# A change to a kernel

A Trainium2 kernel in raw Bass. Each change is traced through the code before it is run; then its result is given, and at the end why.

## The inputs

From the reference program:

~~~python
D_MODEL = 2048
BATCH = 1
SEQ = 256
DEPTH = 1
PLE_DIM = 256
ATTN_WIDTH = D_MODEL // 2
CONV_WIDTH = D_MODEL - ATTN_WIDTH
HEAD_DIM = 64
N_Q_HEADS = ATTN_WIDTH // HEAD_DIM
N_KV_HEADS = 4
GQA_GROUP = N_Q_HEADS // N_KV_HEADS
KV_WIDTH = N_KV_HEADS * HEAD_DIM
WINDOW = 128
BLOCK = 128
ROT_DIM = HEAD_DIM // 4
ROPE_THETA = 500000.0
CONV_K = 3
CONV_GROUPS = 16
EPS = 1e-6
NEG_INF = -1e30
SEG_WIDTHS = (ATTN_WIDTH, KV_WIDTH, KV_WIDTH, ATTN_WIDTH,
              CONV_WIDTH, CONV_WIDTH, CONV_WIDTH, CONV_WIDTH)
IN_WIDTH = sum(SEG_WIDTHS)
SPLITS = [int(v) for v in np.cumsum(SEG_WIDTHS)[:-1]]
RNN_WIDTH = D_MODEL
RNN_BLOCKS = 16
CONV_WIDTH_2 = 4
RG_C = 8.0
N_HEADS = 16
HEAD_DIM_2 = D_MODEL // N_HEADS
KV_RANK = 512
IDX_HEADS = 16
IDX_DIM = 64
TOPK_MAX = 256
Q_BLOCK = 128
PEER_HEADS = 8
PEER_KEYS = 128
PEER_EXPERTS = PEER_KEYS * PEER_KEYS
PEER_QDIM = 256
PEER_TOPK = 16
PEER_CHUNK = 128
IN_WIDTH_2 = sum(SPLITS_2)
_drawn_inputs = setup_inputs
def setup_inputs(seed=0):
    out = dict(first_inputs(seed))
    for name, value in second_inputs(seed + 1).items():
        if name != "x":
            out[name + "_2"] = value
    return out
def setup_inputs(seed=0):
    import zlib
    import numpy as np
    out = dict(_drawn_inputs(seed))
    spreads = {}
    factors = {'q_norm_gain': 8.0,
     'k_norm_gain': 7.057,
     'attn_sinks': 53.744,
     'ple_gate_norm_gain': 4.661,
     'b_ple_gate': 6.616,
     'ple_norm_gain': 2.919,
     'rg_ba_2': 19.215,
     'rg_bx_2': 11.25,
     'kv_norm_g_2': 3.786,
     'idx_ln_g_2': 2.86,
     'idx_ln_b_2': 4.422,
     'conv_b_2': 3.045,
     'norm_ffn_g_2': 3.527}
    for name, (base, spread) in spreads.items():
        noise = np.random.default_rng([zlib.crc32(name.encode()), seed]).standard_normal(out[name].shape)
        drawn = base * np.exp(spread * noise) if base else spread * noise
        out[name] = __import__('jax').numpy.asarray(drawn.astype(out[name].dtype))
    for name, factor in factors.items():
        out[name] = (out[name] * factor).astype(out[name].dtype)
    return out
~~~

## The kernel

This version passes the check below. Parts that the changes do not touch are left out, as marked.

~~~python
from contextlib import ExitStack, contextmanager
import numpy as np
import concourse.bass as bass
from concourse import mybir
F32 = mybir.dt.float32
F32R = mybir.dt.float32r
U32 = mybir.dt.uint32
ALU = mybir.AluOpType
ACT = mybir.ActivationFunctionType
X_AXIS = mybir.AxisListType.X
P = 128
S = 256
TT = S // P
D = 2048
KT = D // P
UNIT = 1024
SLOTS = 4
EPS = 1e-6
NEG = -1e30
# ... lines 20 to 33 left out
PH, PK = 8, 16
KEYS = 128
NB = KEYS
# ... lines 37 to 43 stand in the diff
    FIRST[_name] = _n
    _n += _count
PAIRS = _n
# ... lines 47 to 49 left out
for _name, _count in [("ident", P), ("iota", P), ("band", TT * 2 * P), ("causal", TT * S), ("cos", TT * HALF),
# ... lines 51 to 63 left out
class Steps:
    def __init__(self, eng, sem):
        self.eng, self.sem, self.n, self.offset = eng, sem, 0, 0
# ... lines 67 to 69 left out
    def wait(self):
        self.eng.wait_ge(self.sem, self.offset + self.n)
    @contextmanager
    def turns(self, i, per, count):
        base = self.n
# ... lines 75 to 79 left out
def build(nc, stream, x, p_t, rows, consts, params, rg_w, ukv, keys_t, out):
    ctx = ExitStack()
    with ctx:
        def sb(name, shape, dt=F32):
            return ctx.enter_context(nc.sbuf_tensor(name, shape, dt))
        def sem(name):
            return ctx.enter_context(nc.semaphore(name))
        raw = sb("raw", [P, SLOTS, UNIT])
        w_hi = sb("w_hi", [P, SLOTS, UNIT], F32R)
        w_lo = sb("w_lo", [P, SLOTS, UNIT], F32R)
        act_hi = sb("act_hi", [P, KT, S], F32R)
        act_lo = sb("act_lo", [P, KT, S], F32R)
        big = sb("big", [P, NB * S])
        cst = sb("cst", [P, CONST_W])
        par = sb("par", [P, PARAM_W])
        slot_t = sb("slot_t", [P, 3, S])
        hot = sb("hot", [P, 2, 4, P])
# ... lines 97 to 102 stand in the diff
            return cst[:, CONST[name][0]:CONST[name][1]]
        def pa(name):
            return par[:, PARAM[name][0]:PARAM[name][1]]
        ident = c("ident")
        iota = c("iota")
# ... lines 108 to 163 left out
        V12 = at(13312, 2 * PH * TT * PK).rearrange("p (h a t k) -> p h a t k", h=PH, a=2, t=TT)
        I12 = at(13824, 2 * PH * TT * PK).bitcast(U32).rearrange("p (h a t k) -> p h a t k", h=PH, a=2, t=TT)
        CAND = at(14336, TT * PK * PK).rearrange("p (t n) -> p t n", t=TT)
        CV = at(14848, PH * TT * PK).rearrange("p (h t k) -> p h t k", h=PH, t=TT)
        CP = at(15104, PH * TT * PK).bitcast(U32).rearrange("p (h t k) -> p h t k", h=PH, t=TT)
        I12F = at(15360, 2 * PH * TT * PK).rearrange("p (h a t k) -> p h a t k", h=PH, a=2, t=TT)
        CA = at(15872, 2 * SLOT_N * TT).rearrange("p (a n) -> p a n", a=2)
        CAU = at(16384, 2 * SLOT_N * TT).bitcast(U32).rearrange("p (a n) -> p a n", a=2)
        PICK = at(16896, 3 * SLOT_N * TT).rearrange("p (a h t k) -> p a h t k", a=3, h=PH, t=TT)
        PICKT = at(17664, 3 * SLOT_N * TT).rearrange("p (a t h k) -> p a t h k", a=3, h=PH, t=TT)
# ... lines 174 to 180 stand in the diff
        SQ = at(8192, TT * D).rearrange("p (t n) -> p t n", t=TT)
        ss = stat[:, 0:2]
        std = stat[:, 2:4]
# ... lines 184 to 206 left out
        unit_done = sem("unit_done")
# ... lines 208 to 231 left out
        qkvg_taken_s = [sem(f"qkvg_taken_s{n}") for n in range(2)]
        qkvg_taken_v = [sem(f"qkvg_taken_v{n}") for n in range(2)]
# ... lines 234 to 241 left out
        conv_gate_used = sem("conv_gate_used")
        conv_c = sem("conv_c")
        conv_h_used = sem("conv_h_used")
        conv_b_used = sem("conv_b_used")
        staged = sem("staged")
        scored = sem("scored")
# ... lines 248 to 251 left out
        probs_kept = sem("probs_kept")
        mixed = sem("mixed")
        mix_used = sem("mix_used")
        ym_turned = sem("ym_turned")
        added = [sem(f"added{n}") for n in range(2)]
        gate_pre = sem("gate_pre")
        gate_tanh = sem("gate_tanh")
        gated = [sem(f"gated{n}") for n in range(2)]
# ... lines 260 to 269 left out
        qi_scored = sem("qi_scored")
        rel_ready = sem("rel_ready")
        rel_used = sem("rel_used")
        xr_kept = sem("xr_kept")
        xc_ready = sem("xc_ready")
        w_staged = sem("w_staged")
        rg_done = sem("rg_done")
        rg_exp = sem("rg_exp")
        r_ready = sem("r_ready")
        a_ready = sem("a_ready")
        q2_kept = sem("q2_kept")
        th_used = sem("th_used")
# ... lines 282 to 285 left out
        ga_tanh = sem("ga_tanh")
        gr_used = sem("gr_used")
        k_made = sem("k_made")
        v_made = sem("v_made")
        k_kept = sem("k_kept")
        v_kept = sem("v_kept")
        q_staged = sem("q_staged")
        logits_made = sem("logits_made")
        logits_masked = sem("logits_masked")
        max_ready = sem("max_ready")
        p_exp = sem("p_exp")
        p_ready = sem("p_ready")
        p_turned = sem("p_turned")
        p_kept = sem("p_kept")
        y_made = sem("y_made")
        head_mixed = sem("head_mixed")
        pq_kept = [sem(f"pq_kept{n}") for n in range(2)]
        ps_made = [sem(f"ps_made{n}") for n in range(2)]
        ps_kept = [sem(f"ps_kept{n}") for n in range(2)]
        ps_used = [sem(f"ps_used{n}") for n in range(2)]
# ... lines 306 to 308 left out
        picks_turned = sem("picks_turned")
        slots_kept = sem("slots_kept")
        hot_turn = sem("hot_turn")
        hot1 = sem("hot1")
        hot2 = sem("hot2")
# ... lines 314 to 319 stand in the diff
        y_added = sem("y_added")
        fin_squares = sem("fin_squares")
        fin_mean = sem("fin_mean")
        fin_std = sem("fin_std")
        fin_ready = sem("fin_ready")
        def unit_slot(odd, u):
            return 2 * odd + u
        def split_hi(act, pair, half, odd, first=False):
            for u in range(2):
                s = unit_slot(odd, u)
                act.wait_ge(raw_ready[s], 16 * half + 16)
                if not first:
                    act.wait_ge(unit_done, 2 * pair + u - 3)
                act.activation(w_hi[:, s, :], raw[:, s, :], ACT.Copy).then_inc(hi_ready, 1)
        def split_lo(dve, pair, half, odd, first=False):
            for u in range(2):
                s = unit_slot(odd, u)
                dve.wait_ge(hi_ready, 2 * pair + u + 1)
                if not first:
                    dve.wait_ge(unit_done, 2 * pair + u - 3)
                dve.tensor_tensor(w_lo[:, s, :], raw[:, s, :], w_hi[:, s, :].bitcast(F32),
                                  ALU.subtract).then_inc(lo_ready, 1)
        def ahead(split, eng, part, i, per, k):
            base = FIRST[part] + k + 2
# ... lines 344 to 351 stand in the diff
                    k = 8 * u + kk
                    hi = w_hi[:, s, kk * P:(kk + 1) * P]
                    lo = w_lo[:, s, kk * P:(kk + 1) * P]
                    pe.matmul(out_ap, hi, act_hi[:, k, :], start=(k == 0), stop=False)
                    pe.matmul(out_ap, hi, act_lo[:, k, :], start=False, stop=False)
                    mm = pe.matmul(out_ap, lo, act_hi[:, k, :], start=False, stop=(k == KT - 1))
                mm.then_inc(unit_done, 1)
        def tokens_out(pe, part, i, per, k0, outs):
            for uu in range(8):
                pair = pair_of(part, i, per, k0 + uu // 2)
                s = unit_slot((FIRST[part] + k0 + uu // 2) % 2, uu % 2)
                pe.wait_ge(lo_ready, 2 * pair + uu % 2 + 1)
                for kk in range(2):
# ... lines 365 to 367 left out
                    for t in range(TT):
                        a_hi = act_hi[:, k, t * P:(t + 1) * P]
                        a_lo = act_lo[:, k, t * P:(t + 1) * P]
                        pe.matmul(outs[t], a_hi, hi, start=(k == 0), stop=False)
# ... lines 372 to 378 stand in the diff
            def load(n, turn, s):
                sp.dma_start(raw[:, s, :], stream[bass.ds(n, 1), :, :].rearrange("o p n -> (o p) n"))\
# ... lines 381 to 383 left out
            with sp.Fori(1, UNITS // SLOTS) as q:
# ... lines 385 to 394 left out
        def _(pool):
# ... lines 396 to 399 left out
            with pool.Fori(0, TT) as t:
                with pool.Fori(0, KVH) as g:
                    u = t * KVH + g
                    pool.wait_ge(qk_kept, 16)
                    pool.wait_ge(scored, u + 1)
                    pool.tensor_copy(QST, QT[:, bass.ds(2 * g, 2), bass.ds(t * P, P)]).then_inc(staged, 1)
                    pool.tensor_copy(KST, KTP[:, bass.ds(g, 1), bass.ds(t * P, 2 * P)]
                                     .rearrange("p o n -> p (o n)")).then_inc(staged, 1)
            with pool.Fori(0, KT) as j:
                pool.wait_ge(rgw_ready, 16)
                pool.wait_ge(rg_done, j + 1)
                pool.tensor_copy(WST, RGW[:, bass.ds(j, 1), :].rearrange("p o n -> p (o n)")).then_inc(w_staged, 1)
            pool.wait_ge(q2_kept, H2 + 1)
            with pool.Fori(0, H2) as h:
                pool.wait_ge(logits_made, h + 1)
                pool.tensor_copy(QS2, QT2[:, bass.ds(h, 1), :].rearrange("p o n -> p (o n)")).then_inc(q_staged, 1)
            pool.wait_ge(slots_kept, 3)
            with pool.Fori(0, S // 8) as i:
                pool.wait_ge(hot2, i * 8 + 1)
                pool.tensor_copy(idx8, slot_t[:, 1, bass.ds(i * 8, 8)]).then_inc(g_step, 1)
                pool.wait_ge(g_step, i + 1)
                for s in range(8):
                    pool.wait_ge(hot_used[s % 4], i * 2 + s // 4 + 1)
                    pool.sem_inc(hot_turn, 1)
                    pool.tensor_scalar(hot[:, 1, s % 4, :], iota, idx8[:, s:s + 1], None, ALU.is_equal)\
                        .then_inc(hot2, 1)
        @block.scalar
        def _(act):
# ... lines 428 to 447 left out
            act.activation(act_hi[:, 0:2, :].rearrange("p k n -> p (k n)"), PT, ACT.Copy).then_inc(ple_taken, 1)
# ... lines 449 to 452 left out
            for cb in range(4):
                act.wait_ge(unit_done, cb + 1)
                act.activation(E[:, 0, cb * 512:(cb + 1) * 512], banks[2 * cb][:, :], ACT.Copy).then_inc(ple_taken, 1)
# ... lines 456 to 544 left out
            for t in range(TT):
                act.activation(KW[:, t, 0:80], banks[2 + t][:, 0:80], ACT.Copy).then_inc(kw_kept, 1)
# ... lines 547 to 557 left out
            act.activation(KIT, banks[6][:, 0:S], ACT.Copy).then_inc(ckvt_kept, 1)
            with act.Fori(0, IH // 4) as i:
                for n in range(2):
                    ahead(split_hi, act, "qi", i, 2, n)
                    act.wait_ge(unit_done, 2 * pair_of("qi", i, 2, n) + 2)
                    act.wait_ge(qi_scored, i * 2 + n + 1)
                    act.activation(QIS[:, n, :], banks[n][:, 0:S], ACT.Copy).then_inc(qi_kept, 1)
                    act.wait_ge(qi_scored, i * 2 + n + 2)
                    act.wait_ge(rel_used, i * 8 + 4 * n + 1)
                    for b in range(2):
                        act.activation(REL[:, 2 * b:2 * b + 2, :].rearrange("p a n -> p (a n)"), banks[4 + b][:, :],
                                       ACT.Relu, scale=ID ** -0.5).then_inc(rel_ready, 1)
# ... lines 570 to 572 left out
            with act.Fori(0, KT) as j:
                ahead(split_hi, act, "rnn", j, 2, 0)
                act.wait_ge(unit_done, 2 * pair_of("rnn", j, 2, 0) + 2)
                act.wait_ge(xc_ready, j + 1)
                act.activation(XP[:, 3:3 + S], banks[0][:, 0:S], ACT.Copy).then_inc(xr_kept, 1)
                ahead(split_hi, act, "rnn", j, 2, 1)
                act.wait_ge(rg_done, j + 2)
                act.wait_ge(th_used, j + 1)
                act.activation(RI[:, 0:S], banks[4][:, 0:S], ACT.Exp, scale=-1.0,
                               bias=nba[:, bass.ds(j, 1)]).then_inc(rg_exp, 1)
                act.activation(RI[:, S:2 * S], banks[4][:, S:2 * S], ACT.Exp, scale=-1.0,
                               bias=nbx[:, bass.ds(j, 1)]).then_inc(rg_exp, 1)
                act.wait_ge(unit_done, 2 * pair_of("rnn", j, 2, 1) + 2)
                act.activation(QT2[:, bass.ds(j, 1), :].rearrange("p o n -> p (o n)"), banks[1][:, 0:S],
                               ACT.Copy).then_inc(q2_kept, 1)
                act.wait_ge(r_ready, j + 1)
                act.activation(RA[:, bass.ds(j, 1), :].rearrange("p o n -> p (o n)"), RI[:, 0:S], ACT.Exp,
                               scale=c_neg[:, bass.ds(j, 1)]).then_inc(a_ready, 1)
                act.activation(TH, RI[:, 0:S], ACT.Tanh, scale=c_pos[:, bass.ds(j, 1)]).then_inc(a_ready, 1)
# ... lines 592 to 595 left out
            def head(h, last=False):
                ahead(split_hi, act, "heads", h, 2, 0)
                act.wait_ge(unit_done, 2 * pair_of("heads", h, 2, 0) + 2)
                act.wait_ge(gr_used, h + 1)
                act.activation(TG, banks[0][:, 0:S], ACT.Tanh, scale=0.5).then_inc(gr_tanh, 1)
                act.wait_ge(k_made, h + 1)
                act.activation(KTS, banks[2][:, 0:S], ACT.Copy).then_inc(k_kept, 1)
# ... lines 603 to 607 left out
                for t in range(TT):
                    act.activation(LG[:, t, :], LG[:, t, :], ACT.Exp, bias=nm[:, t:t + 1],
                                   accum_out=esum[:, t:t + 1]).then_inc(p_exp, 1)
                ahead(split_hi, act, "heads", h, 2, 1)
                act.wait_ge(unit_done, 2 * pair_of("heads", h, 2, 1) + 2)
                act.wait_ge(head_mixed, h + 1)
                act.activation(TA, banks[1][:, 0:S], ACT.Tanh, scale=0.5).then_inc(ga_tanh, 1)
                act.wait_ge(p_turned, h + 1)
                act.activation(PTS, banks[5][:, :], ACT.Copy).then_inc(p_kept, 1)
# ... lines 617 to 619 left out
            act.wait_ge(head_mixed, H2 + 1)
            for k in range(4):
                act.activation(act_hi[:, 4 * k:4 * k + 4, :], MIX2[:, 4 * k:4 * k + 4, :], ACT.Copy)\
                   .then_inc(act_hi_ready, 4)
            only_split("w_o", 2)
            for n in range(2):
                act.wait_ge(added[n], 9)
            act.dma_start(x_kept.rearrange("p (t n) -> p t n", t=TT), X).then_inc(x_saved, 16)
# ... lines 628 to 668 stand in the diff
                for n in range(2):
                    ahead(split_hi, act, "v", i, 2, n)
                    expert_hi(i * 2 + (2 + n), n, 2 * pair_of("v", i, 2, n) + 2)
            act.wait_ge(el_ready, NB)
# ... lines 673 to 679 left out
        def _(dve):
# ... lines 681 to 719 left out
            def take_qkvg(c_, i, per, k0, n):
                for k in range(4):
                    ahead(split_lo, dve, "qkvg", i, per, k0 + k)
                dve.wait_ge(unit_done, 2 * pair_of("qkvg", i, per, k0 + 3) + 2)
                dve.tensor_copy(ZT[:, 1, bass.ds(c_ * 512, 512)], banks[2 * n + 1][:, :])\
                   .then_inc(qkvg_taken_v[n], 1)
# ... lines 726 to 729 left out
            for n in range(2):
                dve.wait_ge(qkvg_taken_v[n], 3 - n + 1)
                dve.wait_ge(qkvg_taken_s[n], 3 - n + 1)
# ... lines 733 to 930 left out
                step(dve.tensor_tensor(IWORK[:, t, :], ISC[:, t, :], c("causal")[:, t * S:(t + 1) * S], ALU.add))
# ... lines 932 to 972 left out
            with dve.Fori(0, KT) as j:
                with step.turns(j, 7, KT):
# ... lines 975 to 979 left out
                    for tap in range(1, 4):
# ... lines 981 to 986 left out
                        else:
                            ins.then_inc(xc_ready, 1)
                    ahead(split_lo, dve, "rnn", j, 2, 1)
                    dve.wait_ge(rg_exp, j * 2 + 3)
# ... lines 991 to 1001 left out
                    dve.scalar_tensor_tensor(out=RW[:, bass.ds(j, 1), :].rearrange("p o n -> p (o n)"), in0=TH,
                                             scalar=2.0, in1=THD, op0=ALU.mult, op1=ALU.mult).then_inc(th_used, 1)
            dve.wait_ge(th_used, KT + 1)
            dve.memset(RA[:, :, 0:1], 0.0).then_inc(rw_ready, 1)
            dve.wait_ge(rw_root, 1)
            with dve.Fori(0, H2) as h:
                with step.turns(h, 7, H2):
# ... lines 1009 to 1014 left out
                    dve.tensor_copy(VS.rearrange("p k n -> p (k n)"), banks[3][:, 0:S]).then_inc(v_kept, 1)
                    dve.wait_ge(gr_tanh, h + 1)
                    step.wait()
                    dve.scalar_tensor_tensor(out=HU, in0=TG, scalar=1.0, in1=HU, op0=ALU.add, op1=ALU.mult)\
                       .then_inc(gr_used, 1)
                    dve.wait_ge(logits_made, h + 2)
# ... lines 1021 to 1026 left out
                    dve.wait_ge(p_exp, h * 2 + 3)
# ... lines 1028 to 1033 left out
                    dve.wait_ge(ga_tanh, h + 2)
                    dve.wait_ge(y_made, h + 1)
                    dve.wait_ge(gr_used, h + 2)
# ... lines 1037 to 1041 left out
                    dve.tensor_scalar(row(MIX2), YH, 0.5, None, ALU.mult).then_inc(head_mixed, 1)
# ... lines 1043 to 1047 left out
            for n in range(2):
                dve.wait_ge(added[n], 9)
            normed_rows(4, 9)
            keep_lo(5, pa("ffn_gain"))
            def top16(vals, idx, work):
# ... lines 1053 to 1056 left out
                step(dve.match_replace(work, vals[:, 0:8], work, TAKEN))
                step.wait()
                step(dve.max(vals[:, 8:16], work))
# ... lines 1060 to 1067 stand in the diff
                        if t == TT - 1:
# ... lines 1069 to 1074 stand in the diff
                    step(dve.tensor_tensor(CAND[:, t, :].rearrange("p (a b) -> p a b", a=PK),
                                           V12[:, h, 0, t, :].unsqueeze(2).broadcast_to([P, PK, PK]),
                                           V12[:, h, 1, t, :].unsqueeze(1).broadcast_to([P, PK, PK]), ALU.add))
# ... lines 1078 to 1088 stand in the diff
            step(dve.tensor_copy(I12F.rearrange("p h a t k -> p (h a t k)"),
# ... lines 1090 to 1111 stand in the diff
            step(dve.tensor_tensor(PICK[:, 2, :, :, :].rearrange("p h t k -> p (h t) k"), cv,
                                   crec.unsqueeze(2).broadcast_to([P, PH * TT, PK]), ALU.mult))
            step.wait()
# ... lines 1115 to 1141 stand in the diff
                for n in range(2):
                    ahead(split_lo, dve, "v", i, 2, n)
                    expert_lo(i * 2 + (2 + n), n, i * 2 + (3 + n))
            dve.wait_ge(xf_ready, 16)
            dve.wait_ge(unit_done, UNITS)
# ... lines 1147 to 1156 left out
        def _(pe):
# ... lines 1158 to 1166 left out
            for cb in range(4):
# ... lines 1168 to 1178 left out
                mm.then_inc(unit_done, 1)
# ... lines 1180 to 1183 left out
            with pe.Fori(0, 2) as i:
                for n in range(2):
                    pe.wait_ge(qkvg_taken_s[n], i + 1)
                    pe.wait_ge(qkvg_taken_v[n], i + 1)
                    tokens_out(pe, "qkvg", i, 8, 4 * n, [banks[2 * n][:, :], banks[2 * n + 1][:, :]])
            pe.wait_ge(qkvg_taken_s[0], 3)
            pe.wait_ge(qkvg_taken_v[0], 3)
# ... lines 1191 to 1202 left out
            def conv_pair(j, n):
                pe.wait_ge([conv_gate_used, conv_h_used, conv_h_used, conv_b_used][n], j + 1)
                columns_out(pe, pair_of("conv", j, 4, n), n % 2, banks[n][:, 0:S])
            order = [0, 2, 1, 3]
            with pe.Fori(0, TT) as t:
                with pe.Fori(0, KVH) as g:
                    j = t * KVH + g
                    pe.wait_ge(staged, j * 2 + 2)
                    pe.wait_ge(mix_used, j + 1)
# ... lines 1212 to 1215 left out
                    ins.then_inc(scored, 1)
# ... lines 1217 to 1219 left out
                    pe.wait_ge(probs_kept, j * 2 + 1)
# ... lines 1221 to 1254 left out
            for u in range(2):
                pair = pair_of("kiwi", 0, 2, 0)
# ... lines 1257 to 1269 left out
                mm.then_inc(unit_done, 1)
            for u in range(2):
                pe.wait_ge(lo_ready, 2 * pair_of("kiwi", 0, 2, 1) + u + 1)
                pe.matmul(banks[7][:, 0:2], w_hi[:, 2 + u, 0:P], act_hi[:, 0, 0:2], start=True, stop=True)\
                  .then_inc(unit_done, 1)
# ... lines 1275 to 1285 left out
            with pe.Fori(0, IH // 4) as i:
                for n in range(2):
                    columns_out(pe, pair_of("qi", i, 2, n), n, banks[n][:, 0:S])
                    pe.wait_ge(qi_kept, i * 2 + n + 1)
                    pe.wait_ge(rel_ready, i * 4 + 2 * n + 1)
# ... lines 1291 to 1295 left out
                    ins.then_inc(qi_scored, 1)
            with pe.Fori(0, KT) as j:
                pe.wait_ge(xr_kept, j + 1)
                columns_out(pe, pair_of("rnn", j, 2, 0), 0, banks[0][:, 0:S])
                pe.wait_ge(q2_kept, j + 1)
                columns_out(pe, pair_of("rnn", j, 2, 1), 1, banks[1][:, 0:S])
                pe.wait_ge(xc_ready, j + 2)
                pe.wait_ge(w_staged, j + 1)
                pe.wait_ge(rg_exp, j * 2 + 1)
# ... lines 1305 to 1307 left out
                ins.then_inc(rg_done, 1)
            with pe.Fori(0, H2) as h:
                pe.wait_ge(ukv_ready, h * 16 + 16)
                pe.wait_ge(k_kept, h + 1)
# ... lines 1312 to 1314 left out
                pe.wait_ge(v_kept, h + 1)
# ... lines 1316 to 1320 left out
                pe.wait_ge(gr_used, h + 1)
                columns_out(pe, pair_of("heads", h, 2, 0), 0, banks[0][:, 0:S])
                pe.wait_ge(k_kept, h + 2)
                pe.wait_ge(q_staged, h + 1)
                pe.wait_ge(p_exp, h * 2 + 1)
# ... lines 1326 to 1328 left out
                ins.then_inc(logits_made, 1)
                pe.wait_ge(ga_tanh, h + 1)
                columns_out(pe, pair_of("heads", h, 2, 1), 1, banks[1][:, 0:S])
                pe.wait_ge(p_ready, h * 2 + 2)
                pe.wait_ge(p_kept, h + 1)
# ... lines 1334 to 1338 left out
                pe.wait_ge(p_kept, h + 2)
                pe.wait_ge(v_kept, h + 2)
                pe.wait_ge(head_mixed, h + 1)
                for st in range(2):
                    ins = pe.matmul(banks[6][:, 0:S], VS[:, st, :], PTS[:, st * S:(st + 1) * S], start=(st == 0),
                                    stop=(st == 1))
                ins.then_inc(y_made, 1)
            pe.wait_ge(act_lo_ready, 5 * KT)
# ... lines 1347 to 1386 stand in the diff
                    pe.wait_ge(lo_ready, 2 * pair_of("v", i, 2, n) + u + 1)
                    s = unit_slot(n, u)
                    for t in range(TT):
                        for cc in range(2):
# ... lines 1391 to 1395 left out
                            pe.matmul(o, a_hi, hi, start=first, stop=False, skip_group_check=True)
                            pe.matmul(o, a_hi, lo, start=False, stop=False, skip_group_check=True)
                            mm = pe.matmul(o, a_lo, hi, start=False, stop=last, skip_group_check=True)
                    mm.then_inc(unit_done, 1)
# ... lines 1400 to 1406 left out
def _columns(w):
    n = w.shape[1] // P
    return w.reshape(2, 8, P, n, P).transpose(3, 0, 2, 1, 4).reshape(2 * n, P, UNIT)
# ... lines 1410 to 1412 left out
def _interleave(parts, n):
    return np.stack([a.reshape(n, 2, P, UNIT) for a in parts], 1).reshape(-1, P, UNIT)
def _by_partition(v):
    return np.ascontiguousarray(v.reshape(-1, P).T)
def _stream(i):
    w1, w2 = i["w_in"][0], i["w_in_2"][0]
    o = QKVG_W
    cb, cc, ch, gc = (_columns(w1[:, o + n * 1024:o + (n + 1) * 1024]) for n in range(4))
    cut = {"xr": (0, 2048), "q": (2048, 4096), "ckv": (4096, 4608), "qi": (4608, 5632), "kw": (5632, 5712),
           "gr": (5712, 7760), "ga": (7760, 9808)}
    part = {k: w2[:, a:b] for k, (a, b) in cut.items()}
# ... lines 1424 to 1429 stand in the diff
        _interleave([gc, cc, ch, cb], CONV_J),
        _tokens(i["w_out"][0]),
        _tokens(i["w_ple_gate"][0]),
        _tokens(part["ckv"]),
        _columns(kw), np.zeros((2, P, UNIT), np.float32),
        _columns(part["qi"]),
# ... lines 1436 to 1443 stand in the diff
    q = np.arange(P)[:, None]
    j = np.arange(2 * P)[None, :]
    inside = (j > q) & (j <= q + P)
    band = [np.where(inside & (j >= P), 0, NEG), np.where(inside, 0, NEG)]
    causal = [np.where(j <= q + t * P, 0, NEG) for t in range(TT)]
    freq = np.power(f(500000.0), -np.arange(HALF, dtype=f) * f(2.0) / f(ROT))
    ang = np.arange(S, dtype=f)[:, None] * freq[None, :]
    rope = [fn(ang).reshape(TT, P, HALF).transpose(1, 0, 2).reshape(P, -1) for fn in (np.cos, np.sin)]
    iota = np.broadcast_to(np.arange(P), (P, P))
# ... lines 1453 to 1491 left out
~~~

## The check

Each version is built for the chip and then run in the instruction-level simulator with its race detector on. The run must end, and the outputs must be finite and agree with the reference within bounds. A version can fail by a data race, a semaphore race, a deadlock, NaN or inf, wrong values, a read of memory that it has not written, or a refusal by the build. The simulator fills memory that was never written with NaN and refuses most reads of bytes that still belong to an earlier tile.

## Change 1, to the kernel above

~~~diff
--- before.py
+++ after.py
@@ -37,7 +37,8 @@
 SLOT_N = PH * PK
 PARTS = [("ple", 2), ("qkvg", 4 * QKVG_W // 512), ("conv", 4 * CONV_J), ("w_out", 16), ("gate", 16),
          ("ckv", 4), ("kiwi", 2), ("qi", IH * ID // P), ("rnn", 2 * KT), ("heads", 2 * H2), ("w_o", 16),
-         ("wq", KT), ("u", NB), ("v", NB)]
+         ("wqu", 4 * PH), ("u_decode", 2 * PH), ("u_gates", S // 8), ("u_late", NB // 2), ("v", NB)]
+EARLY = NB // 2
 FIRST = {}
 _n = 0
 for _name, _count in PARTS:
@@ -97,6 +98,7 @@
         stat = sb("stat", [P, 176])
         banks = [ctx.enter_context(nc.psum_tensor(f"bank{i}", [P, 512], F32)) for i in range(8)]
         x_kept = nc.dram_tensor("x_kept", (P, TT * D), F32, kind="Internal").ap()
+        z_kept = nc.dram_tensor("z_kept", (EARLY, P, S), F32, kind="Internal").ap()
         def at(lo, n):
             return big[:, lo:lo + n]
         def c(name):
@@ -174,7 +176,8 @@
         EQ = at(18432, SLOT_N * TT * PK)
         KEYT = at(22528, 2 * KEYS).rearrange("p (a n) -> p a n", a=2)
         G = big[:, :].rearrange("p (b t) -> p b t", b=NB)
-        GZ = hot[:, 0, :, :].rearrange("p a b -> p (a b)").rearrange("p (s n) -> p s n", s=2)
+        GZ = c("band").rearrange("p (s n) -> p s n", s=2)
+        GB = c("causal").rearrange("p (s n) -> p s n", s=2)
         XF = raw[:, :, :].rearrange("p a b -> p (a b)").rearrange("p (t n) -> p t n", t=TT)
         final_row = at(0, D)
         OUT = at(4096, TT * D).rearrange("p (t n) -> p t n", t=TT)
@@ -314,6 +317,9 @@
         hot_used = [sem(f"hot_used{n}") for n in range(4)]
         gate_kept = [sem(f"gate_kept{n}") for n in range(2)]
         gelu_ready = [sem(f"gelu_ready{n}") for n in range(2)]
+        z_saved = [sem(f"z_saved{n}") for n in range(2)]
+        z_back = [sem(f"z_back{n}") for n in range(2)]
+        early_ready = [sem(f"early_ready{n}") for n in range(2)]
         act_ready = [sem(f"act_ready{n}") for n in range(2)]
         eh_ready = sem("eh_ready")
         el_ready = sem("el_ready")
@@ -344,8 +350,8 @@
             split(eng, i * per + base, i * (per // 2) + base // 2, base % 2)
         def pair_of(part, i, per, k):
             return i * per + (FIRST[part] + k)
-        def columns_out(pe, pair, odd, out_ap, n=S):
-            for u in range(2):
+        def columns_out(pe, pair, odd, out_ap, units=(0, 1)):
+            for u in units:
                 s = unit_slot(odd, u)
                 pe.wait_ge(lo_ready, 2 * pair + u + 1)
                 for kk in range(8):
@@ -372,7 +378,7 @@
                         pe.matmul(outs[t], a_hi, lo, start=False, stop=False)
                         mm = pe.matmul(outs[t], a_lo, hi, start=False, stop=(k == KT - 1))
                 mm.then_inc(unit_done, 1)
-        primed = [scored, rg_done, logits_made, hot2, hot_used, conv_b_used, conv_h_used, conv_gate_used, qi_scored, rel_used, xc_ready, th_used, gr_used, head_mixed, ps_made, ps_used, act_ready, qkvg_taken_s, qkvg_taken_v, probs_kept, mix_used, added, gated, rel_ready, xr_kept, q2_kept, rg_exp, k_kept, v_kept, p_exp, ga_tanh, p_kept, ps_kept, gate_kept, gelu_ready]
+        primed = [z_saved, early_ready, scored, rg_done, logits_made, hot2, hot_used, conv_b_used, conv_h_used, conv_gate_used, qi_scored, rel_used, xc_ready, th_used, gr_used, head_mixed, ps_made, ps_used, act_ready, qkvg_taken_s, qkvg_taken_v, probs_kept, mix_used, added, gated, rel_ready, xr_kept, q2_kept, rg_exp, k_kept, v_kept, p_exp, ga_tanh, p_kept, ps_kept, gate_kept, gelu_ready]
         block = ctx.enter_context(nc.Block())
         @block.sync
         def _(sp):
@@ -628,41 +634,77 @@
             act.dma_start(KEYT, keys_t).then_inc(keys_ready, 16)
             square_sums(4, X)
             keep_hi(3, pa("ffn_gain"))
+            def early(pair, b2, n):
+                act.wait_ge(unit_done, 2 * pair + 2)
+                act.wait_ge(z_saved[n], b2 * 16 + 1)
+                act.activation(GZ[:, n, :], banks[2 + n][:, 0:S], ACT.Gelu).then_inc(gelu_ready[n], 1)
+                act.wait_ge(gelu_ready[n], b2 + 2)
+                act.dma_start(z_kept[bass.ds(b2 * 2 + n, 1), :, :].rearrange("o p n -> (o p) n"), GZ[:, n, :])\
+                   .then_inc(z_saved[n], 16)
             with act.Fori(0, PH) as h:
-                for a in range(2):
-                    ahead(split_hi, act, "wq", h, 2, a)
-                    act.wait_ge(unit_done, 2 * pair_of("wq", h, 2, a) + 2)
+                def keep_query(a):
+                    act.wait_ge(unit_done, 2 * pair_of("wqu", h, 4, a) + 2)
                     act.wait_ge(ps_made[a], h + 1)
                     act.activation(PQS[:, a, :], banks[a][:, 0:S], ACT.Copy).then_inc(pq_kept[a], 1)
+                def keep_scores(a):
                     act.wait_ge(ps_made[a], h + 2)
                     act.wait_ge(ps_used[a], h + 1)
                     act.activation(PS[:, a, :, :].rearrange("p t n -> p (t n)"), banks[4 + a][:, 0:S],
                                    ACT.Copy).then_inc(ps_kept[a], 1)
+                ahead(split_hi, act, "wqu", h, 4, 0)
+                keep_query(0)
+                ahead(split_hi, act, "wqu", h, 4, 1)
+                keep_query(1)
+                keep_scores(0)
+                ahead(split_hi, act, "wqu", h, 4, 2)
+                early(pair_of("wqu", h, 4, 2), h, 0)
+                keep_scores(1)
+                ahead(split_hi, act, "wqu", h, 4, 3)
+                early(pair_of("wqu", h, 4, 3), h, 1)
+            def early_turn(i):
+                for n in range(2):
+                    ahead(split_hi, act, "u_decode", i, 2, n)
+                    early(pair_of("u_decode", i, 2, n), i + PH, n)
+            with act.Fori(0, PH // 2) as i:
+                early_turn(i)
             act.wait_ge(pick_diff, 1)
             act.activation(CV, CV, ACT.Exp).then_inc(pick_exp, 1)
-            act.wait_ge(picks_turned, 6)
+            with act.Fori(PH // 2, PH) as i:
+                early_turn(i)
             for a in range(3):
-                act.activation(slot_t[:, a, :], banks[a][:, 0:S], ACT.Copy).then_inc(slots_kept, 1)
+                act.wait_ge(picks_turned, 2 * a + 2)
+                act.activation(slot_t[:, a, :], banks[4 + a][:, 0:S], ACT.Copy).then_inc(slots_kept, 1)
             act.wait_ge(slots_kept, 3)
             act.wait_ge(x_saved, 16)
-            with act.Fori(0, S // 8) as i:
+            with act.Fori(0, S // 16) as i:
                 for n in range(2):
-                    act.wait_ge(hot_used[3], i * 2 + n + 2)
-                    act.activation(G[:, :, bass.ds(i * 8 + 4 * n, 4)],
-                                   banks[n][:, :].rearrange("p (t b) -> p b t", t=4), ACT.Copy)\
-                       .then_inc(gate_kept[n], 1)
-            with act.Fori(0, NB // 2) as i:
+                    def keep_gates(m):
+                        act.wait_ge(hot_used[3], i * 4 + 2 * n + m + 2)
+                        act.activation(G[:, :, bass.ds(i * 16 + (8 * n + 4 * m), 4)],
+                                       banks[m][:, :].rearrange("p (t b) -> p b t", t=4), ACT.Copy)\
+                           .then_inc(gate_kept[m], 1)
+                    ahead(split_hi, act, "u_gates", i, 2, n)
+                    keep_gates(0)
+                    early(pair_of("u_gates", i, 2, n), i + 2 * PH, n)
+                    keep_gates(1)
+            for n in range(2):
+                act.wait_ge(z_saved[n], 16 * (EARLY // 2) + 1)
+            with act.Fori(0, EARLY // 2) as i:
                 for n in range(2):
-                    ahead(split_hi, act, "u", i, 2, n)
-                    act.wait_ge(unit_done, 2 * pair_of("u", i, 2, n) + 2)
+                    ahead(split_hi, act, "u_late", i, 2, n)
+                    act.wait_ge(early_ready[n], i + 1)
+                    act.dma_start(GB[:, n, :], z_kept[bass.ds(i * 2 + n, 1), :, :].rearrange("o p n -> (o p) n"))\
+                       .then_inc(z_back[n], 16)
+                    act.wait_ge(unit_done, 2 * pair_of("u_late", i, 2, n) + 2)
                     act.wait_ge(act_ready[n], i + 1)
-                    act.activation(GZ[:, n, :], banks[n][:, 0:S], ACT.Gelu).then_inc(gelu_ready[n], 1)
+                    act.activation(GZ[:, n, :], banks[2 + n][:, 0:S], ACT.Gelu).then_inc(gelu_ready[n], 1)
             def expert_hi(b, n, done):
                 act.wait_ge(unit_done, done)
                 act.activation(act_hi[:, n, :], G[:, bass.ds(b, 1), :].rearrange("p o n -> p (o n)"), ACT.Copy)\
                    .then_inc(eh_ready, 1)
             for n in range(2):
-                act.wait_ge(act_ready[n], NB // 2 + 1)
+                act.wait_ge(act_ready[n], EARLY // 2 + 1)
+                act.wait_ge(early_ready[n], EARLY // 2 + 1)
             for n in range(2):
                 expert_hi(n, n, 2 * FIRST["v"])
             with act.Fori(0, NB // 2 - 1) as i:
@@ -1060,8 +1102,9 @@
                 step.wait()
                 return dve.max_index(idx[:, 8:16], vals[:, 8:16], work)
             for h in range(PH):
+                ahead(split_lo, dve, "wqu", h, 4, 0)
                 for a in range(2):
-                    ahead(split_lo, dve, "wq", h, 2, a)
+                    ahead(split_lo, dve, "wqu", h, 4, 1 + a)
                     dve.wait_ge(ps_kept[a], h + 2)
                     for t in range(TT):
                         ins = top16(V12[:, h, a, t, :], I12[:, h, a, t, :], PS[:, a, t, :])
@@ -1069,6 +1112,7 @@
                             ins.then_inc(ps_used[a], 1)
                         else:
                             step(ins)
+                ahead(split_lo, dve, "wqu", h, 4, 3)
                 for a in range(2):
                     dve.wait_ge(ps_used[a], h + 2)
                 for t in range(TT):
@@ -1078,11 +1122,16 @@
                     step.wait()
                     step(top16(CV[:, h, t, :], CP[:, h, t, :], CAND[:, t, :]))
             step.wait()
+            lows = iter(range(2 * PH))
+            def more(count=1):
+                for _ in range(count):
+                    ahead(split_lo, dve, "u_decode", 0, 2, next(lows))
             cv = CV.rearrange("p h t k -> p (h t) k")
             step(dve.tensor_copy(crec, cv[:, :, 0:1].rearrange("p a o -> p (a o)")))
             step.wait()
             dve.tensor_tensor(cv, cv, crec.unsqueeze(2).broadcast_to([P, PH * TT, PK]), ALU.subtract)\
                .then_inc(pick_diff, 1)
+            more()
             cp = CP.rearrange("p h t k -> p (h t k)")
             step(dve.tensor_scalar(CAU[:, 0, :], cp, 4, None, ALU.logical_shift_right))
             step(dve.tensor_scalar(CAU[:, 1, :], cp, 15, None, ALU.bitwise_and))
@@ -1090,22 +1139,28 @@
                                  I12.rearrange("p h a t k -> p (h a t k)")))
             step.wait()
             step(dve.tensor_copy(CA.rearrange("p a n -> p (a n)"), CAU.rearrange("p a n -> p (a n)")))
+            more()
             step.wait()
             for a in range(2):
                 step(dve.tensor_tensor(EQ.rearrange("p (n j) -> p n j", j=PK),
                                        CA[:, a, :].unsqueeze(2).broadcast_to([P, SLOT_N * TT, PK]),
                                        iota[:, 0:PK].unsqueeze(1).broadcast_to([P, SLOT_N * TT, PK]), ALU.is_equal))
+                more(2)
                 step.wait()
                 for h in range(PH):
                     eq = EQ[:, h * TT * PK * PK:(h + 1) * TT * PK * PK].rearrange("p (t k j) -> p t k j", t=TT, k=PK)
                     step(dve.tensor_tensor(eq, eq, I12F[:, h, a, :, :].unsqueeze(2).broadcast_to([P, TT, PK, PK]),
                                            ALU.mult))
+                    if h % 4 == 3:
+                        more()
                 step.wait()
                 step(dve.tensor_reduce(PICK[:, a, :, :, :].rearrange("p h t k -> p (h t k)"),
                                        EQ.rearrange("p (n j) -> p n j", j=PK), X_AXIS, ALU.add))
+                more(2)
                 step.wait()
             dve.wait_ge(pick_exp, 1)
             step(dve.tensor_reduce(csum, cv, X_AXIS, ALU.add))
+            more()
             step.wait()
             step(dve.reciprocal(crec, csum))
             step.wait()
@@ -1115,27 +1170,35 @@
             for a in range(3):
                 ins = dve.tensor_copy(PICKT[:, a, :, :, :].rearrange("p t h k -> p h t k"), PICK[:, a, :, :, :])
                 ins.then_inc(picks_ready, 1)
+            for _ in lows:
+                ahead(split_lo, dve, "u_decode", 0, 2, _)
             dve.wait_ge(slots_kept, 3)
-            with dve.Fori(0, S // 8) as i:
-                for s in range(8):
-                    tok = i * 8 + s
-                    dve.wait_ge(hot_used[s % 4], i * 2 + s // 4 + 1)
-                    dve.tensor_scalar(hot[:, 0, s % 4, :], iota, slot_t[:, 0, bass.ds(tok, 1)],
-                                      slot_t[:, 2, bass.ds(tok, 1)], ALU.is_equal, ALU.mult).then_inc(hot1, 1)
+            with dve.Fori(0, S // 16) as i:
+                for n in range(2):
+                    ahead(split_lo, dve, "u_gates", i, 2, n)
+                    for s in range(8):
+                        tok = i * 16 + (8 * n + s)
+                        dve.wait_ge(hot_used[s % 4], i * 4 + (2 * n + s // 4) + 1)
+                        dve.tensor_scalar(hot[:, 0, s % 4, :], iota, slot_t[:, 0, bass.ds(tok, 1)],
+                                          slot_t[:, 2, bass.ds(tok, 1)], ALU.is_equal, ALU.mult).then_inc(hot1, 1)
             for n in range(2):
                 dve.wait_ge(gate_kept[n], S // 8 + 1)
-            with dve.Fori(0, NB // 2) as i:
+            with dve.Fori(0, EARLY // 2) as i:
                 for n in range(2):
-                    ahead(split_lo, dve, "u", i, 2, n)
-                    dve.wait_ge(gelu_ready[n], i + 2)
-                    gb = G[:, bass.ds(i * 2 + n, 1), :].rearrange("p o n -> p (o n)")
-                    dve.tensor_tensor(gb, GZ[:, n, :], gb, ALU.mult).then_inc(act_ready[n], 1)
+                    ahead(split_lo, dve, "u_late", i, 2, n)
+                    dve.wait_ge(gelu_ready[n], i + (EARLY // 2 + 1) + 1)
+                    late = G[:, bass.ds(i * 2 + (EARLY + n), 1), :].rearrange("p o n -> p (o n)")
+                    dve.tensor_tensor(late, GZ[:, n, :], late, ALU.mult).then_inc(act_ready[n], 1)
+                    dve.wait_ge(z_back[n], i * 16 + 16)
+                    back = G[:, bass.ds(i * 2 + n, 1), :].rearrange("p o n -> p (o n)")
+                    dve.tensor_tensor(back, GB[:, n, :], back, ALU.mult).then_inc(early_ready[n], 1)
             def expert_lo(b, n, need):
                 dve.wait_ge(eh_ready, need)
                 dve.tensor_tensor(act_lo[:, n, :], G[:, bass.ds(b, 1), :].rearrange("p o n -> p (o n)"),
                                   act_hi[:, n, :].bitcast(F32), ALU.subtract).then_inc(el_ready, 1)
             for n in range(2):
-                dve.wait_ge(act_ready[n], NB // 2 + 1)
+                dve.wait_ge(act_ready[n], EARLY // 2 + 1)
+                dve.wait_ge(early_ready[n], EARLY // 2 + 1)
             for n in range(2):
                 expert_lo(n, n, n + 1)
             with dve.Fori(0, NB // 2 - 1) as i:
@@ -1347,40 +1410,50 @@
             blocks_out("w_o", added, 4)
             turn_rows(3, 5, 9)
             pe.wait_ge(act_lo_ready, 6 * KT)
+            def experts_in(pair, b2, n, units=(0, 1)):
+                if units[0] == 0:
+                    pe.wait_ge(gelu_ready[n], b2 + 1)
+                columns_out(pe, pair, n, banks[2 + n][:, 0:S], units)
             pe.wait_ge(keys_ready, 16)
             with pe.Fori(0, PH) as h:
                 for a in range(2):
-                    columns_out(pe, pair_of("wq", h, 2, a), a, banks[a][:, 0:S])
+                    pe.wait_ge(pq_kept[a], h)
+                    columns_out(pe, pair_of("wqu", h, 4, a), a, banks[a][:, 0:S])
+                for a in range(2):
                     pe.wait_ge(pq_kept[a], h + 1)
                     pe.wait_ge(ps_kept[a], h + 1)
                     for t in range(TT):
                         ins = pe.matmul(banks[4 + a][:, t * P:(t + 1) * P], PQS[:, a, t * P:(t + 1) * P], KEYT[:, a, :],
                                         start=True, stop=True)
                     ins.then_inc(ps_made[a], 1)
+                    experts_in(pair_of("wqu", h, 4, 2 + a), h, a)
+            with pe.Fori(0, PH) as i:
+                for n in range(2):
+                    experts_in(pair_of("u_decode", i, 2, n), i + PH, n)
             for a in range(2):
                 pe.wait_ge(ps_kept[a], PH + 1)
             for a in range(3):
                 pe.wait_ge(picks_ready, a + 1)
                 for t in range(TT):
-                    pe.transpose(banks[a][:, t * P:(t + 1) * P], PICKT[:, a, t, :, :].rearrange("p h k -> p (h k)"),
+                    pe.transpose(banks[4 + a][:, t * P:(t + 1) * P],
+                                 PICKT[:, a, t, :, :].rearrange("p h k -> p (h k)"),
                                  ident).then_inc(picks_turned, 1)
-            pe.wait_ge(slots_kept, 3)
-            with pe.Fori(0, S // 8) as i:
+            with pe.Fori(0, S // 16) as i:
                 for n in range(2):
-                    pe.wait_ge(gate_kept[n], i + 1)
-                    for s in range(4):
-                        pe.wait_ge(hot1, i * 8 + 4 * n + s + 1)
-                        pe.wait_ge(hot2, i * 8 + 4 * n + s + 2)
-                        pe.matmul(banks[n][:, s * P:(s + 1) * P], hot[:, 1, s, :], hot[:, 0, s, :], start=True,
-                                  stop=True).then_inc(hot_used[s], 1)
-            for n in range(2):
-                pe.wait_ge(gate_kept[n], S // 8 + 1)
-            with pe.Fori(0, NB // 2) as i:
+                    for m in range(2):
+                        experts_in(pair_of("u_gates", i, 2, n), i + 2 * PH, n, units=(m,))
+                        pe.wait_ge(gate_kept[m], i * 2 + n + 1)
+                        for s in range(4):
+                            pe.wait_ge(hot1, i * 16 + (8 * n + 4 * m + s + 1))
+                            pe.wait_ge(hot2, i * 16 + (8 * n + 4 * m + s + 1) + 1)
+                            pe.matmul(banks[m][:, s * P:(s + 1) * P], hot[:, 1, s, :], hot[:, 0, s, :], start=True,
+                                      stop=True).then_inc(hot_used[s], 1)
+            with pe.Fori(0, EARLY // 2) as i:
                 for n in range(2):
-                    pe.wait_ge(gelu_ready[n], i + 1)
-                    columns_out(pe, pair_of("u", i, 2, n), n, banks[n][:, 0:S])
+                    experts_in(pair_of("u_late", i, 2, n), i + EARLY // 2, n)
             for n in range(2):
                 pe.wait_ge(gelu_ready[n], NB // 2 + 1)
+                pe.wait_ge(gate_kept[n], S // 8 + 1)
             def expert(i, n, first=False, last=False):
                 pe.wait_ge(el_ready, i * 2 + n + 1)
                 for u in range(2):
@@ -1424,6 +1497,8 @@
     kw = np.pad(part["kw"], ((0, 0), (0, P - 80)))
     u = i["peer_u_2"][0].reshape(NB, P, 2, 8, P).transpose(0, 2, 4, 3, 1).reshape(2 * NB, P, UNIT)
     v = i["peer_v_2"][0].reshape(NB, P, 2, UNIT).transpose(0, 2, 1, 3).reshape(2 * NB, P, UNIT)
+    wq = _columns(i["peer_wq_2"][0])
+    wqu = np.stack([a.reshape(PH, 4, P, UNIT) for a in (wq, u[0:4 * PH])], 1).reshape(-1, P, UNIT)
     return np.concatenate([
         i["w_ple_proj"][0].reshape(2, P, 4, 512).transpose(2, 1, 0, 3).reshape(4, P, UNIT),
         _tokens(w1[:, :o]),
@@ -1436,8 +1511,8 @@
         _interleave([_columns(part["xr"]), _columns(part["q"])], KT),
         _interleave([_columns(part["gr"]), _columns(part["ga"])], KT),
         _tokens(i["w_o_2"][0]),
-        _columns(i["peer_wq_2"][0]),
-        u, v,
+        wqu,
+        u[4 * PH:], v,
     ])
 def _constants():
     f = np.float32
~~~

### Trace

1. The diff, in order.
- PARTS: "wq" and "u" become wqu 32 pairs, u_decode 16, u_gates 32, u_late 64; EARLY = 64.
- New DRAM tensor `z_kept`, shape (64, 128, 256). GZ moves to the band constant, and GB is placed on causal.
- New semaphores z_saved, z_back, early_ready, two each; z_saved and early_ready join `primed`.
- `columns_out` takes `units`.
- ACT: `early` (banks 2, 3, Gelu, store), the new head loop, two u_decode loops, slot_t from banks 4 to 6, the gate loop of 16 trips and the late loop with reloads.
- DVE: wqu splits, `more()` during decode, gate loop with splits, late products.
- PE: wqu, u_decode, transposes into banks 4 to 6, gates interleaved with single units, u_late; the slots_kept wait is dropped.
- Host: the stream is stacked as wq, u per head, then u[32:].

2. Stream and counts. `_columns` of wq gives 32 units, four per head. `u[0:32]` gives four per head, so each head streams wq pairs 0, 1 and u pairs 2, 3. The pairs total 32 + 16 + 32 + 64 = 144 = 16 + 128, as before. Expert blocks are 2h+n (0 to 15), 16 to 31, 32 to 63, and 64 to 127 in u_late. `b2 * 2 + n` reaches 31*2+1 = 63, inside z_kept. The indices agree.

3. GZ and GB storage. Band is 512 columns and causal is 512 columns, each viewed as 2 x 256. The printed uses of causal lie in the earlier index stage. Each GZ half is rewritten only after `z_saved[n] >= b2*16+1`: with one priming increment, b2=0 needs 1, b2=1 needs 17, b2=31 needs 497. The DMA waits for `gelu_ready[n] >= b2 + 2`, so the Gelu has completed. Only one store per semaphore is in flight. The Trainium skill (DMA: Bandwidth & Descriptors) says a DMA semaphore should be dedicated and be 0 at its first DMA use; z_saved is primed to 1. The arithmetic still works, since 17 is reached only at the full 16. A builder objection to that priming is not shown, so it remains a small risk.

4. Head loop, h=0. PE runs pair 0 into bank 0 and pair 1 into bank 1 with `pq_kept[a] >= 0`, then scores 0, then pair 2 into bank 2. ACT's `ahead(...,0)` splits pair 2 after pair 0 is done, keeps query 0, splits pair 3, keeps query 1 and scores 0. DVE splits pairs 2 and 3 before `ps_kept[0] >= 2`. PE therefore has lo for pair 2 without needing any top16. ACT's `ahead(...,2)` needs pair 2 done, which PE can give. DVE's split of pair 4 then follows, and scores 1 are kept after the Gelu of pair 2. No cycle appears. At h=7, `pq_kept[a] >= 7` still protects banks 0 and 1 from the previous query.

5. Decode. Do the splits run out, or block on pick_exp? `lows` yields 16 values: 1 + 1 + 2*(2+2+2) + 1 = 15, and the tail loop takes the last. Before the pick_exp wait, DVE has asked for 14, up to k=13. ACT passes `pick_diff` after trips 0 to 3, issues the Exp, then runs trips 4 to 7, so hi for k=13 is produced. PE in u_decode waits only on lo_ready and gelu_ready. Decode ends with k=15, which splits pair F+1, where F is FIRST["u_gates"]. Thus lo exists for pairs F and F+1 when the gate loops start.

6. Transposes and slots. Banks 4 and 5 are guarded by `ps_kept[a] >= 9`. ACT reads bank 4+a at `picks_turned >= 2*a+2`, both transposes of that a. The dropped PE wait on slots_kept is covered through hot1, since DVE waits `slots_kept >= 3` before its hot loop.

7. Gate counters at i=0, n=0. PE wants `hot1 >= 1..4` for m=0 and 5..8 for m=1, and hot1 is not primed. hot2 is primed and wants one more. hot_used[3] reaches 2 after m=0, matching ACT's `i*4+2*n+m+2`. At i=15, n=1, m=1 the hot1 target is 240+8+4+4 = 256, exactly S. These counts are right.

8. Does the new order of splits against hot rows let the gate loop start? PE issues `experts_in(..., units=(0,))`, which completes unit 0 of pair F: unit_done = 2F+1. It then waits `hot1 >= 1` before the first hot matmul. Unit 1 of pair F is issued only after all four m=0 matmuls.
DVE's first statement in the loop is `ahead(split_lo, dve, "u_gates", 0, 2, 0)`. With `base = FIRST[part] + k + 2` this is pair F+2. In `split_lo`, u=1 waits `hi_ready >= 2(F+2)+2` and `unit_done >= 2(F+2)+1-3 = 2F+2`. The tensor_scalar that increments hot1 comes after that call on the same DVE queue.
ACT's first statement is `ahead(split_hi, act, "u_gates", 0, 2, 0)`; its u=1 waits for `unit_done >= 2F+2` also.

9. Can something else supply 2F+2? Unit 1 of pair F is the only increment that takes unit_done from 2F+1 to 2F+2, and PE issues it behind hot1. PE needs hot1 >= 4 in all before it. hot1 is incremented only by DVE, behind the split. Pool fills only hot[:, 1] and increments hot2. The DVE queue is strict FIFO per the Trainium skill (TensorE: Matmul & The Clock Gate), and the reorder window of PE does not move a MATMUL ahead. The cycle is DVE on unit_done/hi_ready, ACT on unit_done, PE on hot1. It closes on the first trip, on every schedule.
In the earlier phases, the pair two ahead needed only whole pairs that PE could finish without DVE's following work; here half a pair lies behind the hot rows.

10. Late part, briefly. u_late's gelu target on DVE is i+34: primed 1 plus 32 early plus i+1 late, correct. z_back targets are 16(i+1), and GB reuse waits `early_ready[n] >= i+1`. The reload waits for all stores at 513 = 1 + 32*16. This stage is never reached.

11. Forecast. The certain fault is the three-engine cycle at the first gate trip, with unit_done at 2F+1 and hot1 at 0. The primed DMA semaphore is a mere possibility. The run should stop making progress there, before any output is written.

Verdict before the run: it deadlocks (chance of passing: 3 in 100).

### Result

The version deadlocked.

~~~text
DeadlockException: Deadlock detected!
simulate(): machine quiescent with 6 timeline(s) still parked — deadlock:
  Core 0: DVE waits for ACT, ACT waits for PE, PE waits for DVE.
  The program has branches, so an instruction said to be still to come may never run.
  Core 0: DVE is stuck at I-5192 (RegisterAlu, just before kernel.py:346): hi_ready (Sem104) is 461 and must be >= 462. ACT I-2015 (Activation, kernel.py:339) adds 1 on each pass of its loop, and ACT is stuck in that loop at I-2020; 11 more instructions would add to it.
  Core 0: ACT is stuck at I-2020 (Activation, kernel.py:339): unit_done (Sem106) is 457 and must be >= 458. PE I-8587 (Matmult, kernel.py:363) adds 1 on each pass of its loop, and PE is stuck in that loop at I-8597; 19 more instructions would add to it.
  Core 0: PE is stuck at I-8597 (RegisterAlu, just before kernel.py:1449): hot1 (Sem219) is 0 and must be >= 1. DVE I-5200 (TensorScalarPtr, kernel.py:1182) would add 1, but comes 4 instructions after I-5192, where DVE is stuck; 15 more instructions would add to it.
  Core 0: SP is stuck at I-9110 (FusedRegOps, just before kernel.py:386): lo_ready (Sem105) is 461 and must be >= 462. DVE I-5187 (TensorTensor, kernel.py:346) adds 1 on each pass of its loop, and DVE is stuck in that loop at I-5192; 11 more instructions would add to it.
  Core 0: PL is stuck at I-289 (EventSemaphore, just before kernel.py:430): hot_used0 (Sem221) is 1 and must be >= 2. PE I-8599 (Matmult, kernel.py:1449) would add 1, but comes 1 instruction after I-8597, where PE is stuck; 3 more instructions would add to it.
~~~

## Trying a fix

Steps 8 and 9 found this fault: DVE waits for `hi_ready` 462, ACT for `unit_done` 458, PE for `hot1` 1, so F is 228. The repair must issue the hot rows on DVE before the split; no other engine's order needs changing.

~~~diff
--- before.py
+++ after.py
@@ -1176,5 +1176,4 @@
             with dve.Fori(0, S // 16) as i:
                 for n in range(2):
-                    ahead(split_lo, dve, "u_gates", i, 2, n)
                     for s in range(8):
                         tok = i * 16 + (8 * n + s)
@@ -1182,4 +1181,5 @@
                         dve.tensor_scalar(hot[:, 0, s % 4, :], iota, slot_t[:, 0, bass.ds(tok, 1)],
                                           slot_t[:, 2, bass.ds(tok, 1)], ALU.is_equal, ALU.mult).then_inc(hot1, 1)
+                    ahead(split_lo, dve, "u_gates", i, 2, n)
             for n in range(2):
                 dve.wait_ge(gate_kept[n], S // 8 + 1)
~~~

Both units of the current pair are already split, so the first four rows let PE reach unit 1, which frees the ACT and DVE splits two pairs ahead. The last four rows need only the first hot matmuls. Pair order and all counts stay unchanged. The remaining risk is a fault hidden behind the deadlock, in the late reloads through `z_kept` or the expert handover, which have not yet run; their printed counts agree. Chance of passing: 85 in 100.

The patched version passed the check.

The pass confirms that moving the DVE split breaks the ring, and that the late reloads and the expert handover run through; the patched version was not run on a chip. It cures the fault. "The repair must issue the hot rows on DVE before the split" is too strong: four rows before the second unit's split suffice, or PE could issue both units before its hot matmuls. Neither of these alternatives was run; they follow from the printed waits.

## Why change 1 failed

A look-ahead split may wait only for PE work that needs nothing queued behind that split on its own engine. The rule comes from the code's waits and the Trainium skill's in-order queues. In the kernel before change 1 the hot-row loop had no stream splits or expert units. A chip would hang too, since nothing but these semaphores advances the engines.

The trace in hindsight. The forecast was right, and by the real cause; steps 8 and 9 decided it, and they hold. The result settles that the build accepted `z_saved` primed to 1, step 3's open doubt. The patched version keeps that priming and passes, so the checker accepts it; what a chip does is not settled. The late counters of step 10 were not reached in the failing run, but the patched version keeps them and passes. Step 3 took the earlier uses of causal from printed lines only and named no use of band; the left-out lines could hold more, though the passing run shows no conflict there.

To carry over. When a look-ahead split is placed in a loop where PE also waits for other work of the splitting engine, check for each unit that the `unit_done` value it waits for can be reached without anything queued behind the split on the same engine.
